# A change to a kernel

A Trainium2 kernel in Tile for eight cores. Each change is traced through the code before it is run; then its result is given, and at the end why.

## The inputs

From the reference program:

~~~python
D_MODEL = 1024
BATCH = 1
SEQ = 256
DEPTH = 1
ATTN_WIDTH = D_MODEL // 2
CONV_WIDTH = D_MODEL - ATTN_WIDTH
HEAD_DIM = 64
N_HEADS = ATTN_WIDTH // HEAD_DIM
CONV_GROUPS = 8
MOBA_BLOCK = 256
MOBA_TOPK = 3
QUERY_CHUNK = 32
CONV_K = 3
D_FF = 256 * math.ceil(8 * D_MODEL / 3 / 256)
IN_COLS = 3 * ATTN_WIDTH + 3 * CONV_WIDTH
RMS_EPS = 1e-6
NEG_BIG = -1e30
kernel_name = "hymba_moba_shortconv_convffn_adaln"
_first_inputs = setup_float32
_narrow_inputs = setup_float32
_drawn_inputs = setup_float32
def setup_float32(seed: int = 0) -> dict:
    key = jax.random.key(0)
    ks = jax.random.split(key, 20)
    f32 = jnp.float32
    def nrm(k, shape, scale):
        return jax.random.normal(k, shape, f32) * scale
    L = DEPTH
    return {
        "x": nrm(ks[0], (BATCH, SEQ, D_MODEL), 1.0),
        "c": nrm(ks[1], (BATCH, D_MODEL), 1.0),
        "w_ada": nrm(ks[2], (L, D_MODEL, 6 * D_MODEL), 0.5 * D_MODEL ** -0.5),
        "b_ada": nrm(ks[3], (L, 6 * D_MODEL), 0.01),
        "g_mix": 1.0 + nrm(ks[4], (L, D_MODEL), 0.02),
        "w_in": nrm(ks[5], (L, D_MODEL, IN_COLS), D_MODEL ** -0.5),
        "conv_w": nrm(ks[6], (L, CONV_K, CONV_WIDTH), CONV_K ** -0.5),
        "conv_b": nrm(ks[7], (L, CONV_WIDTH), 0.01),
        "g_attn_out": 1.0 + nrm(ks[8], (L, ATTN_WIDTH), 0.02),
        "g_conv_out": 1.0 + nrm(ks[9], (L, CONV_WIDTH), 0.02),
        "w_out": nrm(ks[10], (L, D_MODEL, D_MODEL), D_MODEL ** -0.5),
        "g_ffn": 1.0 + nrm(ks[11], (L, D_MODEL), 0.02),
        "w_up": nrm(ks[12], (L, D_MODEL, 2 * D_FF), D_MODEL ** -0.5),
        "ffn_conv_w": nrm(ks[13], (L, CONV_K, 2 * D_FF), CONV_K ** -0.5),
        "ffn_conv_b": nrm(ks[14], (L, 2 * D_FF), 0.01),
        "w_down": nrm(ks[15], (L, D_FF, D_MODEL), D_FF ** -0.5),
        "g_final": 1.0 + nrm(ks[16], (D_MODEL,), 0.02),
    }
def setup_float32(seed=0):
    import zlib
    import numpy as np
    out = dict(_first_inputs(seed))
    spreads = {}
    factors = {'b_ada': 3.99,
     'g_mix': 6.605,
     'conv_b': 64.0,
     'g_attn_out': 25.749,
     'g_conv_out': 25.562,
     'g_ffn': 8.0,
     'ffn_conv_b': 33.066,
     'g_final': 8.289}
    for name, (base, spread) in spreads.items():
        noise = np.random.default_rng([zlib.crc32(name.encode()), seed]).standard_normal(out[name].shape)
        drawn = base * np.exp(spread * noise) if base else spread * noise
        out[name] = __import__('jax').numpy.asarray(drawn.astype(out[name].dtype))
    for name, factor in factors.items():
        out[name] = (out[name] * factor).astype(out[name].dtype)
    return out
def setup_float32(seed=0):
    out = dict(_narrow_inputs(seed))
    wider = {'conv_b': 4.96, 'g_attn_out': 3.53, 'g_conv_out': 3.55, 'g_final': 3.28}
    for name, times in wider.items():
        mean = out[name].mean()
        out[name] = (mean + times * (out[name] - mean)).astype(out[name].dtype)
    return out
def setup_float32(seed=0):
    import zlib
    import numpy as np
    out = dict(_drawn_inputs(seed))
    spreads = {}
    factors = {}
    for name, (base, spread) in spreads.items():
        noise = np.random.default_rng([zlib.crc32(name.encode()), seed]).standard_normal(out[name].shape)
        drawn = base * np.exp(spread * noise) if base else spread * noise
        out[name] = __import__('jax').numpy.asarray(drawn.astype(out[name].dtype))
    for name, factor in factors.items():
        out[name] = (out[name] * factor).astype(out[name].dtype)
    return out
def setup_inputs():
    return {k: jnp.asarray(v).astype(jnp.bfloat16) for k, v in setup_float32(0).items()}
~~~

## The kernel

This version passes the check below. Parts that the changes do not touch are left out, as marked.

~~~python
import concourse.bass as bass
from concourse import mybir
ALL = ("core_a", "core_b", "hbm")
BF = mybir.dt.bfloat16
F32 = mybir.dt.float32
FR = mybir.dt.float32r
OP = mybir.AluOpType
AF = mybir.ActivationFunctionType
AX = mybir.AxisListType
EPS = 1e-6
NEG = -1e30
BIG = 40.0
def input_shard_spec():
    return {
        "c": (None, ALL),
        "w_ada": (None, ALL, None),
        "conv_w": (None, None, ALL),
        "conv_b": (None, ALL),
# ... lines 19 to 25 stand in the diff
    out = outs[0]
    with tc.sbuf_pool(name="sb", bufs=1) as sb, tc.psum_pool(name="ps", bufs=7) as ps:
        _body(tc, nc, ins, out, sb, ps)
def _body(tc, nc, ins, out, sb, ps):
    V, A, G, T, S = nc.vector, nc.scalar, nc.gpsimd, nc.tensor, nc.sync
    def tile(shape, dt, name):
        return sb.tile(shape, dt, name=name)
    def bank(dt=F32):
        n = 512 if dt == F32 else 1024
        return ps.tile([128, n], dt, name="bank", tag="bank")
    def after(later, earlier):
        tc.add_manual_dep(
            later.ins, earlier.ins.name,
            mybir.DependencyInfo(mybir.DependencyClass.Sync, mybir.DependencyReason.DATA),
            reason="load order",
        )
    e1 = tile([128, 8, 16], F32, "e1")
    e1b = tile([128, 8, 24], F32, "e1b")
    e1c = tile([128, 8, 8], F32, "e1c")
# ... lines 45 to 56 stand in the diff
        replica_groups=[list(range(8))],
        shared_outs=[b[:] for b in bufs],
        sems=len(bufs),
    ) as cc:
        with tc.manual_schedule():
            slot = iter(cc.sems)
            def send(dst, src, pattern, kind="repeat", **sizes):
                sem = next(slot)
                kw = {"sizes": sizes} if sizes else {}
                inc = cc.remote_dma_broadcast_einops(
                    dst[:], src, remote_sem=sem, **{kind: pattern}, **kw
                )
                cc.wait_inc(sem, inc, acquire=[dst[:]])
            cT = tile([128, 1], BF, "cT")
            S.dma_start(out=cT[:], in_=ins["c"][0, :].rearrange("(p o) -> p o", o=1))
            A.preload_act_table_set("natural_log_exp_and_others")
            wa1 = tile([128, 2048], BF, "wa1")
            for h in range(2):
                S.dma_start(out=wa1[:, 1024 * h : 1024 * h + 1024],
                            in_=ins["w_ada"][0, :, 1024 * h : 1024 * h + 1024])
            xt = tile([128, 2, 1024], BF, "xt")
            S.dma_start(out=xt[:, 0, :], in_=ins["x"][0, 0:128, :])
            rows = tile([64, 128], BF, "rows")
            S.dma_start(out=rows[0:48, :], in_=ins["b_ada"][0, :].rearrange("(j p) -> j p", p=128))
            S.dma_start(out=rows[48:56, :], in_=ins["g_mix"][0, :].rearrange("(j p) -> j p", p=128))
            S.dma_start(out=rows[56:64, :], in_=ins["g_ffn"][0, :].rearrange("(j p) -> j p", p=128))
            S.dma_start(out=xt[:, 1, :], in_=ins["x"][0, 128:256, :])
            pid = S.partition_id()
            in_v = ins["w_in"][0, :, :].rearrange("(k p) (j c) -> p k j c", p=128, c=512)
            wi = tile([128, 8, 6, 64], BF, "wi")
            def load_wi(slot_j, j):
                return S.dma_start(out=wi[:, :, slot_j, :], in_=in_v[:, :, j, bass.ds(pid * 64, 64)])
            onew = tile([128, 512], BF, "onew")
            V.memset(onew[:], 1.0)
            ones = onew[:, 0:128]
            eps = tile([128, 1], F32, "eps")
            V.memset(eps[:], EPS)
            mhalf = tile([128, 1], F32, "mhalf")
            V.memset(mhalf[:], -0.5)
            o512 = tile([128, 128], BF, "o512")
            V.memset(o512[:], 1.0 / 512)
            o16 = tile([128, 128], BF, "o16")
            V.memset(o16[:], 1.0 / 16)
            o1024 = tile([128, 128], BF, "o1024")
            V.memset(o1024[:], 1.0 / 1024)
# ... lines 102 to 104 left out
            V.tensor_copy(out=pc[hi, 0:2], in_=pcz[hi, :])
            rt = tile([128, 3, 2, 258], BF, "rt")
            frow = tile([8, 384], BF, "frow")
            V.memset(frow[:], 0.0)
            warm = ps.tile([128, 512], F32, name="warm", tag="warm", bufs=1)
            def fill(n):
                for _ in range(n):
                    T.matmul(warm[:], lhsT=ones, rhs=onew[:], start=True, stop=True)
            fill(7)
            gpid = G.partition_id()
            vpid = V.partition_id()
            ident = tile([128, 128], BF, "ident")
            G.affine_select(
                out=ident[:], in_=ones, pattern=[[-1, 128]], compare_op=OP.is_equal,
                fill=0.0, base=0, channel_multiplier=1,
            )
            slopes = tile([128, 8], F32, "slopes")
            for h in range(8):
                G.memset(slopes[:, h : h + 1], 2.0 ** -(h + 1))
            slope = tile([128, 1], F32, "slope")
            G.tensor_copy(out=slope[:], in_=slopes[:, bass.ds(gpid, 1)])
            dist = tile([128, 2, 256], F32, "dist")
            G.iota(dist[:], pattern=[[-128, 2], [1, 256]], base=0, channel_multiplier=-1,
                   allow_small_or_imprecise_dtypes=True)
            fw_v = ins["ffn_conv_w"][0, :, :].rearrange("k (h c) -> k h c", h=2)
            fb_v = ins["ffn_conv_b"][0, :].rearrange("(h c) -> h c", h=2)
            for h in range(2):
                G.dma_start(out=frow[3 * h : 3 * h + 3, 0:352], in_=fw_v[:, h, bass.ds(gpid * 352, 352)])
            G.dma_start(out=frow[6:8, 0:352], in_=fb_v[:, bass.ds(gpid * 352, 352)])
            sc = tile([128, 8], F32, "sc")
            V.tensor_scalar(out=sc[:, 0:1], in0=cT[:], scalar1=-1.0, scalar2=BIG, op0=OP.mult, op1=OP.min)
            A.activation(out=sc[:, 1:2], in_=sc[:, 0:1], func=AF.Exp)
            V.tensor_scalar(out=sc[:, 2:3], in0=sc[:, 1:2], scalar1=1.0, scalar2=None, op0=OP.add)
            V.reciprocal(out=sc[:, 3:4], in_=sc[:, 2:3])
            silc = tile([128, 2], BF, "silc")
            V.tensor_tensor(out=silc[:, 0:1], in0=sc[:, 3:4], in1=cT[:], op=OP.mult)
            V.scalar_tensor_tensor(out=silc[:, 1:2], in0=sc[:, 3:4], scalar=cT[:], in1=silc[:, 0:1],
                                   op0=OP.mult, op1=OP.subtract)
            bias = tile([128, 2, 256], BF, "bias")
            V.tensor_scalar(out=bias[:], in0=dist[:], scalar1=slope[:], scalar2=None, op0=OP.mult)
            def gemv_mm(w, n):
                p = bank()
                for j in range(n):
                    mm = T.matmul(p[:, 2 * j : 2 * j + 2], lhsT=w[:, 128 * j : 128 * j + 128], rhs=silc[:], start=True, stop=True)
                return p, mm
            def gemv_red(name, p, n):
                o = tile([128, n], F32, name)
                V.tensor_reduce(out=o[:], in_=p[:, 0 : 2 * n].rearrange("p (j o) -> p j o", o=2), axis=AX.X, op=OP.add)
                return o
            e1p, e1_ins = gemv_mm(wa1, 16)
            fill(1)
            e1s = gemv_red("e1s", e1p, 16)
            send(e1, e1s[:], "R p f -> S p R f")
            after(load_wi(0, 0), e1_ins)
            load_wi(1, 1)
            load_wi(2, 3)
            load_wi(3, 4)
            load_wi(4, 2)
            load_wi(5, 5)
            cw = tile([128, 5], BF, "cw")
# ... lines 165 to 175 stand in the diff
            wu = tile([128, 8, 2, 352], BF, "wu")
            def load_wu(i):
                k, h = 4 * (i % 2), 1 - i // 2
                return S.dma_start(out=wu[:, k : k + 4, h, :], in_=up_v[:, k : k + 4, h, bass.ds(pid * 352, 352)])
# ... lines 180 to 187 stand in the diff
            )
            fsq = tile([128, 2, 2], F32, "fsq")
            xsq = tile([128, 2, 1024], BF, "xsq")
            rsx = tile([128, 2], F32, "rsx")
            dx = tile([128, 2, 2, 128], BF, "dx")
            xTr = tile([128, 8, 256], FR, "xTr")
            fse = tile([128, 2], F32, "fse")
            def xsq_a(t):
                A.activation(out=xsq[:, t, 0:512], in_=xt[:, t, 0:512], func=AF.Square, accum_out=fsq[:, t, 0:1])
            def xsq_v(t):
                V.scalar_tensor_tensor(out=xsq[:, t, 512:1024], in0=xt[:, t, 512:1024], scalar=1.0, in1=xt[:, t, 512:1024],
                                       op0=OP.mult, op1=OP.mult, accum_out=fsq[:, t, 1:2])
                V.tensor_scalar(out=fse[:, t : t + 1], in0=fsq[:, t, 1:2], scalar1=1.0 / 1024, scalar2=EPS, op0=OP.mult, op1=OP.add)
            def xrs(t):
                A.activation(out=rsx[:, t : t + 1], in_=fsq[:, t, 0:1], func=AF.Ln, scale=1.0 / 1024, bias=fse[:, t : t + 1])
                A.activation(out=rsx[:, t : t + 1], in_=rsx[:, t : t + 1], func=AF.Exp, scale=-0.5)
            def xdiag(t):
                r = rsx[:, t : t + 1]
                V.tensor_scalar(out=dx[:, t, 0, :], in0=ident[:], scalar1=r, scalar2=None, op0=OP.mult)
                V.scalar_tensor_tensor(out=dx[:, t, 1, :], in0=ident[:], scalar=r, in1=dx[:, t, 0, :], op0=OP.mult, op1=OP.subtract)
            pts = {}
            def xtrans(t):
                for g in range(2):
                    p = pts[t, g] = bank()
                    for kk in range(4):
                        k = 4 * g + kk
                        for z in range(2):
                            T.matmul(p[:, 128 * kk : 128 * kk + 128], lhsT=xt[:, t, 128 * k : 128 * k + 128],
                                     rhs=dx[:, t, z, :], start=(z == 0), stop=(z == 1))
            def ev(t, g, eng):
                o = xTr[:, 4 * g : 4 * g + 4, 128 * t : 128 * t + 128]
                i = pts[t, g][:].rearrange("p (k q) -> p k q", q=128)
                (A.copy if eng is A else V.tensor_copy)(out=o, in_=i)
            psm = bank()
            T.matmul(psm[:, 0:64], lhsT=rows[:], rhs=ident[0:64, 0:64], start=True, stop=True)
            smt = tile([128, 64], F32, "smt")
            gmix, gffn = smt[:, 48:56], smt[:, 56:64]
            gm1 = tile([128, 8], F32, "gm1")
            fill(4)
            xsq_a(0)
            xsq_v(0)
            A.copy(out=smt[:], in_=psm[:, 0:64])
# ... lines 230 to 232 left out
            G.tensor_scalar(out=gm1[:], in0=smt[:, 8:16], scalar1=1.0, scalar2=None, op0=OP.add)
            G.tensor_tensor(out=gm1[:], in0=gm1[:], in1=gmix, op=OP.mult)
            m1 = tile([128, 8, 16], F32, "m1")
            G.tensor_tensor(out=m1[:, 0:4, :], in0=e1[:, 0:4, :], in1=e1[:, 4:8, :], op=OP.add)
            G.tensor_tensor(out=m1[:, 0:2, :], in0=m1[:, 0:2, :], in1=m1[:, 2:4, :], op=OP.add)
            G.tensor_tensor(out=m1[:, 0, :], in0=m1[:, 0, :], in1=m1[:, 1, :], op=OP.add)
            A1 = tile([128, 8], F32, "A1")
            G.tensor_tensor(out=A1[:], in0=m1[:, 0, 8:16], in1=gmix, op=OP.mult)
            G.tensor_tensor(out=A1[:], in0=A1[:], in1=gm1[:], op=OP.add)
            sh1 = tile([128, 8], F32, "sh1")
            G.tensor_tensor(out=sh1[:], in0=m1[:, 0, 0:8], in1=smt[:, 0:8], op=OP.add)
            sh1b = tile([128, 8], BF, "sh1b")
            G.tensor_copy(out=sh1b[:], in_=sh1[:])
            xdiag(0)
            xtrans(0)
            xrs(1)
            xdiag(1)
            ev(0, 0, A)
            ev(0, 1, V)
            xtrans(1)
            wsc = tile([128, 8, 128], FR, "wsc")
            hT = tile([128, 8, 256], BF, "hT")
            def scale_w(k, eng):
                i = wi[:, k, 0:2, :].rearrange("p j c -> p (j c)")
                if eng is A:
                    A.activation(out=wsc[:, k, :], in_=i, func=AF.Copy, scale=A1[:, k : k + 1])
                else:
                    eng.tensor_scalar(out=wsc[:, k, :], in0=i, scalar1=A1[:, k : k + 1], scalar2=None, op0=OP.mult)
            def scale_x(k, eng):
                a, b = A1[:, k : k + 1], sh1[:, k : k + 1]
                if eng is A:
                    A.activation(out=hT[:, k, :], in_=xTr[:, k, :], func=AF.Identity, scale=a, bias=b)
                else:
                    eng.tensor_scalar(out=hT[:, k, :], in0=xTr[:, k, :], scalar1=a, scalar2=b, op0=OP.mult, op1=OP.add)
            def stat(name, dst, w, sq, n, eng):
                p = bank()
                T.matmul(p[0:16, 0:n], lhsT=w, rhs=sq, start=True, stop=True)
                o = tile([16, n], BF, name)
                r = (A.copy if eng is A else V.tensor_copy)(out=o[:], in_=p[0:16, 0:n])
                send(dst, o[:], "R p f -> S (R p) f")
                return r
            for k in (0, 1, 7):
                scale_w(k, G)
            scale_w(2, A)
            ev(1, 0, A)
            for k in (5, 6):
                scale_w(k, V)
            ev(1, 1, V)
            for k in (3, 4):
                scale_w(k, A)
            psw = bank()
            swt = tile([128, 1], F32, "swt")
# ... lines 285 to 314 stand in the diff
            sm = tile([128, 2], F32, "sm")
            pe = tile([128, 2, 256], BF, "pe")
            dgs = tile([128, 2, 128], BF, "dgs")
            PT = tile([128, 2, 256], BF, "PT")
            pscore = []
            def score(t):
                n = 128 * (t + 1)
                p = bank()
                T.matmul(p[:, 0:n], lhsT=ident[:], rhs=bias[:, t, 0:n], start=True, stop=False)
                pscore.append(p)
            def score2(t):
                n = 128 * (t + 1)
                T.matmul(pscore[t][:, 0:n], lhsT=qr[:, 128 * t : 128 * t + 128], rhs=kr[:, 0:n], start=False, stop=True)
            def smax(t):
                V.tensor_reduce(out=nm[:, t : t + 1], in_=pscore[t][:, 0 : 128 * (t + 1)], axis=AX.X, op=OP.max, negate=True)
            def sexp(t):
                n = 128 * (t + 1)
                A.activation(out=pe[:, t, 0:n], in_=pscore[t][:, 0:n], func=AF.Exp, bias=nm[:, t : t + 1],
                             accum_out=sm[:, t : t + 1])
            def sdiag(t):
                V.reciprocal(out=sm[:, t : t + 1], in_=sm[:, t : t + 1])
                V.tensor_scalar(out=dgs[:, t, :], in0=ident[:], scalar1=sm[:, t : t + 1], scalar2=None, op0=OP.mult)
            def ptrans(t):
                p = bank()
                for b in range(t + 1):
# ... lines 340 to 348 stand in the diff
            score2(0)
            score2(1)
            smax(0)
            smax(1)
            fct = tile([128, 3, 8], F32, "fct")
            A.copy(out=fct[:].rearrange("p m c -> p (m c)"), in_=pft[:, 0:24])
            sexp(0)
            sexp(1)
            dgc = tile([128, 3, 64], FR, "dgc")
            for k in range(3):
                G.tensor_scalar(out=dgc[hi, k, :], in0=ident[hi, 64:128], scalar1=cf[hi, k : k + 1], scalar2=None, op0=OP.mult)
            dgw = tile([128, 3, 6, 128], BF, "dgw")
            for m in range(3):
                G.tensor_tensor(
                    out=dgw[:, m, :, :], in0=ident[:].unsqueeze(1).to_broadcast([128, 6, 128]),
                    in1=fct[:, m, 0:6].unsqueeze(2).to_broadcast([128, 6, 128]), op=OP.mult)
            puc = bank()
            for k in range(8):
                T.matmul(puc[:, 0:256], lhsT=wi[:, k, 2:4, :].rearrange("p j c -> p (j c)"), rhs=hT[:, k, :],
                         start=(k == 0), stop=(k == 7))
            pv = bank()
            for t in range(2):
                for k in range(8):
                    T.matmul(pv[:, 64 * t : 64 * t + 64], lhsT=hT[:, k, 128 * t : 128 * t + 128], rhs=wi[:, k, 4, :],
                             start=(k == 0), stop=(k == 7))
            sdiag(0)
            sdiag(1)
            ptrans(0)
            vt = tile([128, 2, 64], BF, "vt")
            A.copy(out=vt[:].rearrange("p t d -> p (t d)"), in_=pv[:, 0:128])
            ptrans(1)
            uu = tile([128, 256], F32, "uu")
# ... lines 381 to 387 stand in the diff
                    T.matmul(pbg[hi, 0:256], lhsT=wi[:, k, 5, :], rhs=hT[:, k, :], start=(k == 0), stop=(k == 7))
            bg(range(2))
            pa = bank()
            for t in range(2):
# ... lines 392 to 401 stand in the diff
            e1bs = gemv_red("e1bs", e1bp, 24)
            send(e1b, e1bs[:], "R p f -> S p R f")
            tcc = tile([128, 256], F32, "tcc")
            A.activation(out=tcc[hi, :], in_=pcc[hi, 0:256], func=AF.Identity, bias=cf[hi, 3:4])
            sqa = tile([64, 256], BF, "sqa")
            A.activation(out=sqa[:], in_=pa[lo, 0:256], func=AF.Square)
            yc = tile([128, 256], F32, "yc")
            V.tensor_tensor(out=yc[hi, :], in0=pbg[hi, 0:256], in1=tcc[hi, :], op=OP.mult)
            mixc = tile([128, 256], BF, "mixc")
            V.tensor_scalar(out=mixc[hi, :], in0=yc[hi, :], scalar1=cf[hi, 4:5], scalar2=None, op0=OP.mult)
            send(emc, mixc[hi, :], "R (p s) f -> S (R p) s f", p=16, s=4)
            stat("ssa", esa, o512[lo, 0:16], sqa[:], 256, V)
            sqc = tile([128, 256], BF, "sqc")
            A.activation(out=sqc[hi, :], in_=yc[hi, :], func=AF.Square)
            for t in range(2):
                T.matmul(pft[:, 128 + 128 * t : 256 + 128 * t], lhsT=xo[:, t, :], rhs=ident[:], start=True, stop=True)
            ssc_ins = stat("ssc", esc, o512[hi, 0:16], sqc[hi, :], 256, A)
            xTo = tile([128, 256], F32, "xTo")
# ... lines 420 to 426 stand in the diff
                r = tile([128, nt], F32, name)
                A.activation(out=r[:], in_=p[:, 0:nt], func=AF.Ln, bias=eps[:])
                A.activation(out=r[:], in_=r[:], func=AF.Exp, scale=-0.5)
                return r
            def wout(e, b):
                p = bank()
                for s in range(4):
# ... lines 434 to 455 stand in the diff
            gt1 = tile([128, 1], F32, "gt1")
            V.tensor_copy(out=gt1[:], in_=m2[:, bass.ds(vpid, 1)])
            sh2 = m2[:, 8:16]
            A2 = tile([128, 8], F32, "A2")
# ... lines 460 to 490 stand in the diff
                if eng is A:
                    A.activation(out=h2[:, t, k, 0:128], in_=ex[t][:, k, :], func=AF.Copy, scale=a)
                else:
                    eng.tensor_scalar(out=h2[:, t, k, 0:128], in0=ex[t][:, k, :], scalar1=a, scalar2=None, op0=OP.mult)
            def up(t, m, h):
                n = msz[m]
                r = slice(0, n)
# ... lines 498 to 504 stand in the diff
                    V.tensor_scalar(out=rt[r, m, h, 0:2], in0=p[0:n, 128:129].to_broadcast([n, 2]), scalar1=-1.0, scalar2=None,
                                    op0=OP.mult)
                    V.scalar_tensor_tensor(out=bb[r, m, h : h + 1], in0=p[0:n, 128:129], scalar=fcs[r, m, h : h + 1],
                                           in1=fcb[r, m, h : h + 1], op0=OP.mult, op1=OP.add)
            def conv(t, m):
                n = msz[m]
                r = slice(0, n)
                p = pcv[t, m] = bank()
                for h in (1, 0):
                    for k in range(3):
                        T.matmul(p[0:n, 128 * h : 128 * h + 128], lhsT=dgw[r, m, 3 * h + k, 0:n],
                                 rhs=rt[r, m, h, 128 * t + k : 128 * t + k + 128], start=(k == 0), stop=(k == 2))
            def gate(t, m):
                n = msz[m]
                r = slice(0, n)
                p = pcv[t, m]
                th = tile([128, 128], F32, f"th{t}{m}")
                hg = tile([128, 128], F32, f"hg{t}{m}")
                A.activation(out=hg[r, :], in_=p[0:n, 128:256], func=AF.Identity, scale=0.5, bias=bb[r, m, 1:2])
# ... lines 524 to 546 stand in the diff
            for k in range(8):
# ... lines 548 to 562 stand in the diff
                up(1, m, 1)
            up(0, 0, 0)
            up(0, 1, 0)
            conv(0, 0)
            gate(0, 0)
# ... lines 568 to 620 stand in the diff
~~~

## The check

Each version is built for the chip and then run in the instruction-level simulator with its race detector on. The run must end, and the outputs must be finite and agree with the reference within bounds. A version can fail by a data race, a semaphore race, a deadlock, NaN or inf, wrong values, a read of memory that it has not written, or a refusal by the build. The simulator fills memory that was never written with NaN and refuses most reads of bytes that still belong to an earlier tile. Tile gives a tile its slot at its first write; tiles of one tag take their slots in the order in which the code first writes them, while other ready work may be reordered; a deadlock over slots is found when the kernel is built.

## Change 1, to the kernel above

~~~diff
--- before.py
+++ after.py
@@ -19,7 +19,8 @@
         "g_attn_out": (None, ALL),
         "g_conv_out": (None, ALL),
         "w_out": (None, None, ALL),
-        "w_down": (None, ALL, None),
+        "w_down": (None, None, ALL),
+        "g_final": (ALL,),
     }
 def kernel(tc, ins, outs):
     nc = tc.nc
@@ -45,12 +46,12 @@
     ema = tile([128, 4, 256], BF, "ema")
     emc = tile([128, 4, 256], BF, "emc")
     ex = [tile([128, 8, 128], BF, f"ex{t}") for t in range(2)]
-    ey = [tile([128, 8, 128], BF, f"ey{t}") for t in range(2)]
-    ef = [tile([128, 8, 128], BF, f"ef{t}") for t in range(2)]
+    ef = [tile([128, 8, 130], BF, f"ef{t}") for t in range(2)]
     esa = tile([128, 256], BF, "esa")
     esc = tile([128, 256], BF, "esc")
+    ea = [[tile([n, 8, 128], BF, f"ea{t}{m}") for m, n in enumerate((128, 128, 96))] for t in range(2)]
     esx = [tile([128, 128], BF, f"esx{t}") for t in range(2)]
-    bufs = [e1, e1b, e1c, ema, emc, *ex, *ey, *ef, esa, esc, *esx]
+    bufs = [e1, e1b, e1c, ema, emc, *ex, *ea[0], *ea[1], *ef, esa, esc, *esx]
     msz = [128, 128, 96]
     lo, hi = slice(0, 64), slice(64, 128)
     with tc.collective(
@@ -165,11 +166,11 @@
             S.dma_start(out=cw[hi, 0:3], in_=ins["conv_w"][0, :, :].rearrange("k p -> p k"))
             S.dma_start(out=cw[hi, 3:4], in_=ins["conv_b"][0, :].rearrange("(p o) -> p o", o=1))
             S.dma_start(out=cw[hi, 4:5], in_=ins["g_conv_out"][0, :].rearrange("(p o) -> p o", o=1))
+            ga = tile([64, 1], BF, "ga")
+            S.dma_start(out=ga[:], in_=ins["g_attn_out"][0, :].rearrange("(p o) -> p o", o=1))
             wa2 = tile([128, 4096], BF, "wa2")
             S.dma_start(out=wa2[:, 0:1536], in_=ins["w_ada"][0, :, 2048:3584])
             S.dma_start(out=wa2[:, 1536:3072], in_=ins["w_ada"][0, :, 3584:5120])
-            ga = tile([64, 1], BF, "ga")
-            S.dma_start(out=ga[:], in_=ins["g_attn_out"][0, :].rearrange("(p o) -> p o", o=1))
             wo = tile([128, 2, 4, 128], BF, "wo")
             S.dma_start(out=wo[:], in_=ins["w_out"][0, :, :].rearrange("(b p s) c -> p b s c", b=2, s=4))
             up_v = ins["w_up"][0, :, :].rearrange("(k p) (h c) -> p k h c", p=128, h=2)
@@ -180,8 +181,9 @@
             load_wu(0)
             load_wu(1)
             S.dma_start(out=wa2[:, 3072:4096], in_=ins["w_ada"][0, :, 5120:6144])
-            wd = tile([128, 3, 1024], BF, "wd")
-            grow = tile([8, 128], BF, "grow")
+            wd = tile([128, 8, 2, 128], BF, "wd")
+            wd2 = tile([96, 8, 128], BF, "wd2")
+            grow = tile([128, 128], BF, "grow")
             G.affine_select(
                 out=bias[:], in_=bias[:], pattern=[[128, 2], [-1, 256]], compare_op=OP.is_ge,
                 fill=NEG, base=0, channel_multiplier=1,
@@ -285,30 +287,25 @@
             for k in range(8):
                 T.matmul(psw[:, 0:1], lhsT=wi[:, k, 0:2, :].rearrange("p j c -> p (j c)"), rhs=sh1b[:, k : k + 1],
                          start=(k == 0), stop=(k == 7))
-            pqk = [bank(), bank()]
-            for t in range(2):
-                for n, k in enumerate((2, 0, 1, 3, 7, 5, 6, 4)):
-                    T.matmul(pqk[t][:, 0:128], lhsT=wsc[:, k, :], rhs=xTr[:, k, 128 * t : 128 * t + 128],
-                             start=(n == 0), stop=(n == 7))
+            pqk = bank()
+            for n, k in enumerate((2, 0, 1, 3, 7, 5, 6, 4)):
+                T.matmul(pqk[:, 0:256], lhsT=wsc[:, k, :], rhs=xTr[:, k, :], start=(n == 0), stop=(n == 7))
             qr = tile([64, 256], FR, "qr")
             kr = tile([64, 256], FR, "kr")
-            def qk(t):
-                tok = slice(128 * t, 128 * t + 128)
-                V.tensor_scalar(out=qr[:, tok], in0=pqk[t][lo, 0:128], scalar1=swt[lo, :], scalar2=0.125, op0=OP.add, op1=OP.mult)
-                A.activation(out=kr[:, tok], in_=pqk[t][hi, 0:128], func=AF.Identity, bias=swt[hi, :])
             for k in (5, 6, 7):
                 scale_x(k, G)
             A.copy(out=swt[:], in_=psw[:, 0:1])
             scale_x(0, A)
             cf = tile([128, 5], F32, "cf")
             gaf = tile([64, 1], F32, "gaf")
-            qk(0)
             scale_x(3, V)
-            qk(1)
+            V.tensor_scalar(out=qr[:], in0=pqk[lo, 0:256], scalar1=swt[lo, :], scalar2=0.125, op0=OP.add, op1=OP.mult)
+            V.tensor_scalar(out=kr[:], in0=pqk[hi, 0:256], scalar1=swt[hi, :], scalar2=None, op0=OP.add)
             scale_x(1, A)
+            scale_x(2, A)
+            V.tensor_copy(out=cf[hi, :], in_=cw[hi, :])
+            V.tensor_copy(out=gaf[:], in_=ga[:])
             scale_x(4, V)
-            V.tensor_copy(out=cf[hi, :], in_=cw[hi, :])
-            scale_x(2, V)
             xo = tile([128, 2, 128], BF, "xo")
             G.tensor_copy(out=xo[:], in_=xt[:, :, bass.ds(gpid * 128, 128)])
             nm = tile([128, 2], F32, "nm")
@@ -340,9 +337,11 @@
                     T.matmul(p[:, 128 * b : 128 * b + 128], lhsT=pe[:, t, 128 * b : 128 * b + 128], rhs=dgs[:, t, :],
                              start=True, stop=True)
                 (V.tensor_copy if t else A.copy)(out=PT[:, t, 0 : 128 * (t + 1)], in_=p[:, 0 : 128 * (t + 1)])
+            def chan(m):
+                return bass.ds(m, 128, 2) if m < 2 else slice(256, 384)
             pft = bank()
             for m in range(3):
-                T.matmul(pft[:, 8 * m : 8 * m + 8], lhsT=frow[:, 128 * m : 128 * m + 128], rhs=ident[0:8, 0:8],
+                T.matmul(pft[:, 8 * m : 8 * m + 8], lhsT=frow[:, chan(m)], rhs=ident[0:8, 0:8],
                          start=True, stop=True)
             score(0)
             score(1)
@@ -381,7 +380,6 @@
             A.copy(out=uu[hi, :], in_=puc[lo, 0:256])
             e1bp, _ = gemv_mm(wa2, 24)
             V.tensor_tensor(out=pc[hi, 2:258], in0=puc[hi, 0:256], in1=uu[hi, :], op=OP.mult)
-            V.tensor_copy(out=gaf[:], in_=ga[:])
             pbg = bank()
             def bg(ks):
                 for k in ks:
@@ -392,10 +390,12 @@
                 for b in range(t + 1):
                     T.matmul(pa[0:64, 128 * t : 128 * t + 128], lhsT=vt[:, b, :], rhs=PT[:, t, 128 * b : 128 * b + 128],
                              start=(b == 0), stop=(b == t))
+            bg(range(2, 6))
             pcc = bank()
             for k in range(3):
                 T.matmul(pcc[hi, 0:256], lhsT=dgc[hi, k, :], rhs=pc[hi, k : k + 256], start=(k == 0), stop=(k == 2))
-            bg(range(2, 8))
+            bg(range(6, 8))
+            fill(2)
             mixa = tile([64, 256], BF, "mixa")
             V.tensor_scalar(out=mixa[:], in0=pa[lo, 0:256], scalar1=gaf[:], scalar2=None, op0=OP.mult)
             send(ema, mixa[:], "R (p s) f -> S (R p) s f", p=16, s=4)
@@ -420,7 +420,6 @@
             A.copy(out=xTo[:], in_=pft[:, 128:384])
             after(load_wu(2), ssc_ins)
             load_wu(3)
-            S.dma_start(out=grow[:], in_=ins["g_final"][:].rearrange("(q f) -> q f", f=128))
             def rs_rows(name, e, nt):
                 p = bank()
                 T.matmul(p[:, 0:nt], lhsT=o16[:], rhs=e[:], start=True, stop=True)
@@ -434,22 +433,18 @@
                     T.matmul(p[:, 0:256], lhsT=wo[:, b, s, :], rhs=e[:, s, :], start=(s == 0), stop=(s == 3))
                 return p
             pwa = wout(ema, 0)
-            rsa = rs_rows("rsa", esa, 256)
-            rsc = rs_rows("rsc", esc, 256)
+            pst = bank()
+            T.matmul(pst[:, 0:256], lhsT=o16[:], rhs=esa[:], start=True, stop=True)
+            T.matmul(pst[:, 256:512], lhsT=o16[:], rhs=esc[:], start=True, stop=True)
             pwc = wout(emc, 1)
-            blk = tile([128, 128], F32, "blk")
-            G.memset(blk[:], 1.0 / 1024)
-            bv = blk[:].rearrange("p (a b) -> p a b", b=8)
-            G.affine_select(out=bv, in_=bv, pattern=[[-8, 16], [0, 8]], compare_op=OP.is_ge, fill=0.0, base=0,
-                            channel_multiplier=1)
-            G.affine_select(out=bv, in_=bv, pattern=[[8, 16], [0, 8]], compare_op=OP.is_ge, fill=0.0, base=7,
-                            channel_multiplier=-1)
-            rep8 = tile([8, 16, 8], BF, "rep8")
-            G.tensor_copy(out=rep8[:], in_=ident[0:8, 0:8].unsqueeze(1).to_broadcast([8, 16, 8]))
+            rsm = tile([128, 2, 256], F32, "rsm")
+            pst_v = pst[:].rearrange("p (b t) -> p b t", b=2)
+            for t in range(2):
+                tok = slice(128 * t, 128 * t + 128)
+                A.activation(out=rsm[:, :, tok], in_=pst_v[:, :, tok], func=AF.Ln, bias=eps[:])
+                A.activation(out=rsm[:, :, tok], in_=rsm[:, :, tok], func=AF.Exp, scale=-0.5)
             e1cp, _ = gemv_mm(wa2[:, 3072:4096], 8)
-            e1cs = gemv_red("e1cs", e1cp, 8)
-            fill(6)
-            send(e1c, e1cs[:], "R p f -> S p R f")
+            fill(4)
             m2 = tile([128, 24], F32, "m2")
             V.tensor_reduce(out=m2[:], in_=e1b[:].rearrange("p r c -> p c r"), axis=AX.X, op=OP.add)
             V.tensor_tensor(out=m2[:], in0=m2[:], in1=smt[:, 16:40], op=OP.add)
@@ -460,31 +455,38 @@
             V.scalar_tensor_tensor(out=A2[:], in0=m2[:, 16:24], scalar=1.0, in1=gffn, op0=OP.add, op1=OP.mult)
             h2 = tile([128, 2, 8, 130], BF, "h2")
             G.tensor_copy(out=h2[:, 0, :, 128:129], in_=sh2.unsqueeze(2))
+            x1 = []
+            for t in range(2):
+                tok = slice(128 * t, 128 * t + 128)
+                ta = tile([128, 128], F32, f"ta{t}")
+                V.scalar_tensor_tensor(out=ta[:], in0=pwa[:, tok], scalar=gt1[:], in1=rsm[:, 0, tok], op0=OP.mult, op1=OP.mult)
+                tcv = tile([128, 128], F32, f"tcv{t}")
+                V.scalar_tensor_tensor(out=tcv[:], in0=pwc[:, tok], scalar=gt1[:], in1=rsm[:, 1, tok], op0=OP.mult, op1=OP.mult)
+                V.tensor_tensor(out=ta[:], in0=ta[:], in1=xTo[:, tok], op=OP.add)
+                x1.append(tile([128, 128], BF, f"x1{t}"))
+                V.tensor_tensor(out=x1[t][:], in0=tcv[:], in1=ta[:], op=OP.add)
+                send(ex[t], x1[t][:], "R p f -> S p R f")
+                sq = tile([128, 128], BF, f"sqx{t}")
+                A.activation(out=sq[:], in_=x1[t][:], func=AF.Square)
+                ssx_ins = stat(f"ssx{t}", esx[t], o1024[:, 0:16], sq[:], 128, A)
+                fill(2)
+            e1cs = gemv_red("e1cs", e1cp, 8)
+            send(e1c, e1cs[:], "R p f -> S p R f")
+            wd_v = ins["w_down"][0, :, :].rearrange("(r q) c -> r q c", r=8)
+            wd_dma = S.dma_start(out=wd[:].rearrange("p r s c -> p r (s c)"),
+                                 in_=wd_v[:, 0:256, :].rearrange("r (p s) c -> p r (s c)", s=2))
+            after(wd_dma, ssx_ins)
+            S.dma_start(out=wd2[:], in_=wd_v[:, 256:352, :].rearrange("r p c -> p r c"))
+            S.dma_start(out=grow[:], in_=ins["g_final"][:].partition_broadcast(128))
             bb = tile([128, 3, 2], F32, "bb")
             fcb = tile([128, 3, 2], F32, "fcb")
-            V.tensor_copy(out=fcb[:], in_=fct[:, :, 6:8])
-            V.tensor_scalar(out=fcb[:, :, 1:2], in0=fcb[:, :, 1:2], scalar1=0.5, scalar2=None, op0=OP.mult)
+            G.tensor_copy(out=fcb[:], in_=fct[:, :, 6:8])
+            G.tensor_scalar(out=fcb[:, :, 1:2], in0=fcb[:, :, 1:2], scalar1=0.5, scalar2=None, op0=OP.mult)
             fcs = tile([128, 3, 2], F32, "fcs")
-            V.tensor_reduce(out=fcs[:], in_=fct[:, :, 0:6].rearrange("p m (h k) -> p m h k", k=3), axis=AX.X, op=OP.add)
-            V.tensor_scalar(out=fcs[:, :, 1:2], in0=fcs[:, :, 1:2], scalar1=0.5, scalar2=None, op0=OP.mult)
-            ta = tile([128, 256], F32, "ta")
-            V.scalar_tensor_tensor(out=ta[:], in0=pwa[:, 0:256], scalar=gt1[:], in1=rsa[:], op0=OP.mult, op1=OP.mult)
-            for t in range(2):
-                tok = slice(128 * t, 128 * t + 128)
-                tcv = tile([128, 128], F32, f"tcv{t}")
-                V.scalar_tensor_tensor(out=tcv[:], in0=pwc[:, tok], scalar=gt1[:], in1=rsc[:, tok], op0=OP.mult, op1=OP.mult)
-                V.tensor_tensor(out=ta[:, tok], in0=ta[:, tok], in1=xTo[:, tok], op=OP.add)
-                x1 = tile([128, 128], BF, f"x1{t}")
-                x1_ins = V.tensor_tensor(out=x1[:], in0=tcv[:], in1=ta[:, tok], op=OP.add)
-                send(ex[t], x1[:], "R p f -> S p R f")
-                sq = tile([128, 128], BF, f"sqx{t}")
-                A.activation(out=sq[:], in_=x1[:], func=AF.Square)
-                ssx_ins = stat(f"ssx{t}", esx[t], o1024[:, 0:16], sq[:], 128, A)
-                fill(3)
-            wd_dma = S.dma_start(out=wd[:, 0:2, :], in_=ins["w_down"][0, 0:256, :].rearrange("(m p) c -> p m c", p=128))
-            after(wd_dma, ssx_ins)
-            S.dma_start(out=wd[0:96, 2, :], in_=ins["w_down"][0, 256:352, :])
-            act = tile([128, 3, 256], BF, "act")
+            fc6 = fct[:, :, 0:6].rearrange("p m (h k) -> p m h k", k=3)
+            G.tensor_tensor(out=fcs[:], in0=fc6[:, :, :, 0], in1=fc6[:, :, :, 1], op=OP.add)
+            G.tensor_tensor(out=fcs[:], in0=fcs[:], in1=fc6[:, :, :, 2], op=OP.add)
+            G.tensor_scalar(out=fcs[:, :, 1:2], in0=fcs[:, :, 1:2], scalar1=0.5, scalar2=None, op0=OP.mult)
             pcv, rs2 = {}, {}
             def mod2(t, k, eng):
                 a = A2[:, k : k + 1]
@@ -498,7 +500,7 @@
                 p = bank()
                 w = 129 - t
                 for k in range(8):
-                    T.matmul(p[0:n, 0:w], lhsT=wu[:, k, h, 128 * m : 128 * m + n], rhs=h2[:, t, k, 0:w],
+                    T.matmul(p[0:n, 0:w], lhsT=wu[:, k, h, chan(m) if m < 2 else slice(256, 352)], rhs=h2[:, t, k, 0:w],
                              start=(k == 0), stop=(k == 7))
                 V.tensor_tensor(out=rt[r, m, h, 2 + 128 * t : 130 + 128 * t], in0=p[0:n, 0:128], in1=rs2[t][r, :], op=OP.mult)
                 if t == 0:
@@ -524,23 +526,36 @@
                 A.activation(out=th[r, :], in_=p[0:n, 128:256], func=AF.Tanh, scale=0.5, bias=bb[r, m, 1:2])
                 V.scalar_tensor_tensor(out=hg[r, :], in0=p[0:n, 0:128], scalar=bb[r, m, 0:1], in1=hg[r, :],
                                        op0=OP.add, op1=OP.mult)
-                V.scalar_tensor_tensor(out=act[r, m, 128 * t : 128 * t + 128], in0=th[r, :], scalar=1.0, in1=hg[r, :],
-                                       op0=OP.add, op1=OP.mult)
+                act = tile([128, 128], BF, f"act{t}{m}")
+                V.scalar_tensor_tensor(out=act[r, :], in0=th[r, :], scalar=1.0, in1=hg[r, :], op0=OP.add, op1=OP.mult)
+                send(ea[t][m], act[r, :], "R p f -> S p R f")
             py = {}
-            def down(t, ms):
+            def down(t, m):
+                if m == 0:
+                    py[t] = bank()
+                for r in range(8):
+                    T.matmul(py[t][:, 0:128], lhsT=ea[t][m][:, r, :], rhs=wd[:, r, m, :] if m < 2 else wd2[:, r, :],
+                             start=(m == 0 and r == 0), stop=(m == 2 and r == 7))
+            def final(t):
                 tok = slice(128 * t, 128 * t + 128)
-                if ms[0] == 0:
-                    py[t] = [bank(), bank()]
-                for m in ms:
-                    n = msz[m]
-                    for c in range(2):
-                        T.matmul(py[t][c][:], lhsT=act[0:n, m, tok], rhs=wd[0:n, m, 512 * c : 512 * c + 512],
-                                 start=(m == 0), stop=(m == 2))
-                if ms[-1] == 2:
-                    yp = tile([128, 1024], BF, f"yp{t}")
-                    V.tensor_copy(out=yp[:, 0:512], in_=py[t][0][:])
-                    A.copy(out=yp[:, 512:1024], in_=py[t][1][:])
-                    send(ey[t], yp[:], "R (S t) (q f) -> S (t q) R f", "rearrange", t=16, q=8)
+                x2 = tile([128, 128], F32, f"x2{t}")
+                V.tensor_tensor(out=x2[:], in0=py[t][:, 0:128], in1=gr[:, 0:128], op=OP.mult)
+                V.tensor_tensor(out=x2[:], in0=x2[:], in1=gr[:, 128 + 128 * t : 256 + 128 * t], op=OP.add)
+                fo = tile([128, 130], BF, f"fo{t}")
+                sj = tile([128, 128], BF, f"sj{t}")
+                A.activation(out=sj[:], in_=x2[:], func=AF.Square, accum_out=fo[:, 128:130].bitcast(F32))
+                V.tensor_tensor(out=fo[:, 0:128], in0=x2[:], in1=grow[:], op=OP.mult)
+                send(ef[t], fo[:], "R p f -> S p R f")
+            def finish(t):
+                st = tile([128, 2], F32, f"st{t}")
+                V.tensor_reduce(out=st[:, 0:1], in_=ef[t][:, :, 128:130].bitcast(F32).rearrange("p r o -> p (r o)"),
+                                axis=AX.X, op=OP.add)
+                A.activation(out=st[:, 1:2], in_=st[:, 0:1], func=AF.Ln, scale=1.0 / 1024, bias=eps[:])
+                A.activation(out=st[:, 1:2], in_=st[:, 1:2], func=AF.Exp, scale=-0.5)
+                o = tile([128, 8, 128], BF, f"o{t}")
+                V.tensor_scalar(out=o[:, 0:5, :], in0=ef[t][:, 0:5, 0:128], scalar1=st[:, 1:2], scalar2=None, op0=OP.mult)
+                A.activation(out=o[:, 5:8, :], in_=ef[t][:, 5:8, 0:128], func=AF.Copy, scale=st[:, 1:2])
+                S.dma_start(out=out[0, 128 * t : 128 * t + 128, :], in_=o[:].rearrange("p r f -> p (r f)"))
             for k in range(8):
                 mod2(0, k, A if k in (2, 5) else V)
             rs2[0] = rs_rows("rs20", esx[0], 128)
@@ -548,15 +563,6 @@
                 mod2(1, k, G if k > 4 else V)
             for m in range(3):
                 up(0, m, 1)
-            m3 = tile([128, 8], F32, "m3")
-            V.tensor_reduce(out=m3[:], in_=e1c[:].rearrange("p r c -> p c r"), axis=AX.X, op=OP.add)
-            V.tensor_tensor(out=m3[:], in0=m3[:], in1=smt[:, 40:48], op=OP.add)
-            xs = []
-            for t in range(2):
-                xs.append(tile([128, 16, 8], BF, f"xs{t}"))
-                G.tensor_copy(out=xs[t][:], in_=ex[t][:, :, bass.ds(gpid * 16, 16)].rearrange("p k t -> p t k"))
-            g2r = tile([128, 16, 8], BF, "g2r")
-            G.tensor_copy(out=g2r[:], in_=m3[:].unsqueeze(1).to_broadcast([128, 16, 8]))
             rs2[1] = rs_rows("rs21", esx[1], 128)
             A.preload_act_table_set("exp_and_others")
             for m in range(3):
@@ -568,53 +574,36 @@
             up(0, 2, 0)
             conv(0, 1)
             gate(0, 1)
+            m3 = tile([128, 8], F32, "m3")
+            V.tensor_reduce(out=m3[:], in_=e1c[:].rearrange("p r c -> p c r"), axis=AX.X, op=OP.add)
+            V.tensor_tensor(out=m3[:], in0=m3[:], in1=smt[:, 40:48], op=OP.add)
+            g2b = tile([128, 128], BF, "g2b")
+            V.tensor_copy(out=g2b[:], in_=m3[:, bass.ds(vpid, 1)].to_broadcast([128, 128]))
             pgg = bank()
-            T.matmul(pgg[:, 0:128], lhsT=g2r[:].rearrange("p t q -> p (t q)"), rhs=ident[:], start=True, stop=True)
-            T.matmul(pgg[:, 128:256], lhsT=rep8[:].rearrange("p t q -> p (t q)"), rhs=grow[:], start=True, stop=True)
+            T.matmul(pgg[:, 0:128], lhsT=g2b[:], rhs=ident[:], start=True, stop=True)
             for t in range(2):
-                T.matmul(pgg[:, 256 + 128 * t : 384 + 128 * t], lhsT=xs[t][:].rearrange("p t k -> p (t k)"), rhs=ident[:],
-                         start=True, stop=True)
-            ggf = tile([128, 512], F32, "ggf")
-            A.copy(out=ggf[:], in_=pgg[:])
-            xres = ggf[:, 256:512]
+                T.matmul(pgg[:, 128 + 128 * t : 256 + 128 * t], lhsT=x1[t][:], rhs=ident[:], start=True, stop=True)
+            gr = tile([128, 384], F32, "gr")
+            A.copy(out=gr[:], in_=pgg[:, 0:384])
             up(1, 0, 0)
             conv(0, 2)
             gate(0, 2)
             up(1, 1, 0)
             conv(1, 0)
             gate(1, 0)
+            down(0, 0)
             up(1, 2, 0)
             conv(1, 1)
             gate(1, 1)
-            down(0, (0, 1))
+            down(0, 1)
             conv(1, 2)
             gate(1, 2)
-            down(0, (2,))
-            down(1, (0, 1, 2))
             A.preload_act_table_set("natural_log_exp_and_others")
-            for t in range(2):
-                px = bank()
-                for r in range(8):
-                    T.matmul(px[:, 0:128], lhsT=ident[:], rhs=ey[t][:, r, :], start=(r == 0), stop=(r == 7))
-                x2 = tile([128, 128], F32, f"x2{t}")
-                V.tensor_tensor(out=x2[:], in0=px[:, 0:128], in1=ggf[:, 0:128], op=OP.mult)
-                V.tensor_tensor(out=x2[:], in0=x2[:], in1=xres[:, 128 * t : 128 * t + 128], op=OP.add)
-                sj = tile([128, 128], BF, f"sj{t}")
-                fs = tile([128, 1], F32, f"fs{t}")
-                V.scalar_tensor_tensor(out=sj[:], in0=x2[:], scalar=1.0, in1=x2[:], op0=OP.mult, op1=OP.mult, accum_out=fs[:])
-                pf = bank()
-                T.matmul(pf[:, 0:1], lhsT=blk[:], rhs=fs[:], start=True, stop=True)
-                fr = tile([128, 1], F32, f"fr{t}")
-                if t == 0:
-                    V.tensor_scalar(out=fr[:], in0=pf[:, 0:1], scalar1=EPS, scalar2=None, op0=OP.add)
-                    G.tensor_tensor(out=fr[:], in0=fr[:], in1=mhalf[:], op=OP.pow)
-                else:
-                    A.activation(out=fr[:], in_=pf[:, 0:1], func=AF.Ln, bias=eps[:])
-                    A.activation(out=fr[:], in_=fr[:], func=AF.Exp, scale=-0.5)
-                fo = tile([128, 128], BF, f"fo{t}")
-                fo_ins = V.scalar_tensor_tensor(out=fo[:], in0=x2[:], scalar=fr[:], in1=ggf[:, 128:256], op0=OP.mult, op1=OP.mult)
-                send(ef[t], fo[:], "R (t q) f -> S (R t) q f", t=16, q=8)
-            for t in range(2):
-                st = S.dma_start(out=out[0, 128 * t : 128 * t + 128, :], in_=ef[t][:].rearrange("p q f -> p (q f)"))
-                if t == 0:
-                    after(st, fo_ins)
+            down(0, 2)
+            final(0)
+            down(1, 0)
+            down(1, 1)
+            finish(0)
+            down(1, 2)
+            final(1)
+            finish(1)
~~~

### Trace

1. The diff, hunk by hunk.
 - Shards: `w_down` is split on columns (2816 x 128 per core) and `g_final` is split (128 per core).
 - Buffers: `ey` goes, `ef` becomes `[128, 8, 130]`, six `ea` tiles arrive, `bufs` changes.
 - Loads: `ga` moves earlier; `wd`, `wd2`, `grow` get new shapes.
 - QK: one bank `pqk` for 256 tokens; `kr` moves to the Vector engine; `scale_x(2)` moves to A; `gaf` is copied earlier.
 - `chan(m)` gives strided FFN channels in `frow` and `wu`.
 - `bg` is split 2/4/2, with a `fill(2)`.
 - `pst` and `rsm` replace `rsa` and `rsc`; `blk`, `rep8` go.
 - The x1 loop moves up, the `e1c` send moves below it, the `w_down` loads follow; `fcb` and `fcs` move to G.
 - `act` is sent per (t, m); `down` is rewritten, `final` and `finish` are new; `g2b`, `gr` replace `g2r`, `ggf`.

2. Semaphore slots. `slot = iter(cc.sems)` with `sems=len(bufs)`. Does the count of sends match? `bufs`: e1, e1b, e1c, ema, emc = 5; ex 2, ea 6, ef 2, esa, esc, esx 2, total 19. Sends: e1, e1b, emc, ema, ssa, ssc = 6; ex0, ssx0, ex1, ssx1 = 10; e1c = 11; six gates = 17; two finals = 19. Each send takes its own semaphore and writes its own destination once, so no increment can meet another's wait.

3. Channel matching. D_FF = 256*11 = 2816, or 352 per core. `chan(0)` is 0,2,...,254, `chan(1)` is 1,3,...,255, and m=2 is 256..351. So partition p of `ea[t][m]`, slice r, holds channel 352r+2p+m for m < 2, and channel 352r+256+p for m=2. The load `"r (p s) c -> p r (s c)", s=2` puts row 352r+2p+s in `wd[p, r, s, :]`. First trip (p=0, m=0): row 352r; last (p=127, m=1): row 352r+255. `wd2[p, r]` is row 352r+256+p, p up to 95. All agree. Taps and biases use the same `chan` through `frow`, where columns 352..383 are zeroed by `V.memset(frow[:], 0.0)`. The `wu` index ends at 255 or 352, inside 352.

4. Unwritten partitions at m=2. Is any of `act` rows 96..127 read? The write is `act[r, :]` with r = 0:96, the send source is `act[r, :]`, and `ea[t][2]` has 96 partitions. `wd2` also has 96, so contraction sizes agree and no unwritten byte is touched.

5. QK. `pqk[:, 0:256]` is 1 KiB of one bank, one group, start at n=0, stop at n=7, k running over all eight. The Vector engine reads `pqk[lo]` and `pqk[hi]` with `swt`, written by A from `psw`. Each instruction has one PSUM tensor and a pointer scalar in SBUF, which the Trainium skill's PSUM page permits. The output starts at partition 0 while `pqk[hi]` starts at 64; does that meet the Vector hang clause? That clause needs two SBUF tensor inputs, absent here. `scale_x` covers 5,6,7 on G, 0,1,2 on A, 3,4 on V: all of `hT`. `gaf` is copied after `ga`'s load, a tracked dependency.

6. `bg` split: `pbg[hi]` opens at k=0 and closes at k=7; the matmuls in between go to `pa`, `pcc`, `warm`, each its own bank. The accumulated bits are untouched.

7. `pst`: two matmuls with start in one bank, columns 0:256 and 256:512. The second clears bits of the first. Does anything accumulate afterwards onto 0:256? No; both are single matmuls, and data survive a clearing. `rsm[:, b, tok]` is written by Ln then Exp per half, before the x1 reads. `ta` and `tcv` then reproduce the old sums.

8. Bank slots (7 plus `warm`). At the x1 loop: pwa, pst, pwc, e1cp and one stat bank, 5. Around scores: pft, two scores, puc, pv, 5. Later: pft, e1bp, pbg, pa, pcc, 5. At the end: py[0] opens at `down(0, 0)`, with up, conv banks and `pgg` drained by `gr`; py[1] opens after `final(0)` in the text. No first write depends on a reader that sits behind it.

9. Waits across cores. T in `down(0, 0)` needs `ea[0][0]` from every core; each core sends it after `gate(0, 0)`, which precedes `down(0, 0)`. `finish(0)` on V needs every `final(0)`, which needs `down(0, 2)`, earlier still. `final(1)` after it depends on `down(1, *)`, whose gates come before. The x1 send precedes the `e1c` send, and `m3` is read far later. No cycle appears. `after(wd_dma, ssx_ins)` waits on an A copy that needs no later S load.

10. The packed statistic. `fo[:, 128:130].bitcast(F32)` starts at byte 256, a multiple of 4; in `ef` the pitch is 260 bytes = 65 words, so r=7 reads byte 7*260+256 = 2076, aligned. The skill's SBUF page asks only element alignment. The send of all 130 columns follows the A accumulator and the V product: both write the same tile, so the send depends on both. The copy is bf16 to bf16, with no cast, so the word's halves arrive as raw bits. `"p r o -> p (r o)"` merges a dimension of size 1, giving eight words at step 65; whether the builder merges unequal steps there is not shown, though size 1 makes it well formed.

11. Final arithmetic. `g2b` holds gate m3[p, vpid] along each row; its product with the identity gives out[i, j] = gate[j], the core's own 128 channels. `x1[t]` transposed gives [token, channel]. `py[t]` is [token, channel] too. `grow` is the core's `g_final` on every partition. Sum over r of the eight squares over 1024 is the full mean. Output columns `p (r f)` are channel 128r+f. The order is right, and down-projection sums are now fp32.

12. Tables and removed names. Tanh gates all precede `A.preload_act_table_set("natural_log_exp_and_others")`; Square and Copy are used afterwards with Ln and Exp. `rs_rows` stays for rs20, rs21. No printed line still reads `rsa`, `ggf`, `blk`, `xs` or `x1_ins`. G works on `fct`, in SBUF, not PSUM.

13. Weighing. No race, unmatched semaphore, slot cycle or layout mismatch followed from the lines. The riskiest new access is the fp32 word inside the bf16 `ef`; the even pitch of 130 and the tracked write through `accum_out=fo[:, 128:130].bitcast(F32)` before `send(ef[t], fo[:], ...)` close it. The remaining doubt is builder handling of that view. The forecast is a pass.

Verdict before the run: it passes the check (chance of passing: 80 in 100).

### Result

The version produced NaN or inf.

~~~text
concourse.bass_interp.WorkerFailure: Worker process crashed during simulation: 1 (exit code 1), 3 (exit code 1), 7 (exit code 1)
Worker 1 raised bass_rust.NonfiniteError: fo0_919 has 1 nan elements, 0.006009615384615385%
(The other workers' errors are in this exception's `raised`, and on stderr.)
~~~

## Trying a fix

The message names `fo0` and one NaN element at 0.006009615384615385%, which is 1 of 16640 = 128 * 130: one bf16 element of `fo[0]`. A NaN in `x2` would spoil that partition's product and its sum too, so more than one element. The changed line `accum_out=fo[:, 128:130].bitcast(F32)` writes an fp32 sum over two bf16 elements, and `send(ef[t], fo[:], ...)` reads them as bf16. The low half holds arbitrary mantissa bits; where its eight exponent bits are all ones it is a bf16 NaN or inf, about one partition in 256. A repair can send finite bf16 values without losing the sum's precision. A rounded sum in column 128 and its residual in column 129 do so in the same send; `finish` then adds both columns. No other printed send carries a bitcast.

~~~diff
--- before.py
+++ after.py
@@ -544,11 +544,15 @@
                 fo = tile([128, 130], BF, f"fo{t}")
                 sj = tile([128, 128], BF, f"sj{t}")
-                A.activation(out=sj[:], in_=x2[:], func=AF.Square, accum_out=fo[:, 128:130].bitcast(F32))
+                fs = tile([128, 1], F32, f"fs{t}")
+                A.activation(out=sj[:], in_=x2[:], func=AF.Square, accum_out=fs[:])
+                V.tensor_copy(out=fo[:, 128:129], in_=fs[:])
+                V.tensor_tensor(out=fo[:, 129:130], in0=fs[:], in1=fo[:, 128:129], op=OP.subtract)
                 V.tensor_tensor(out=fo[:, 0:128], in0=x2[:], in1=grow[:], op=OP.mult)
                 send(ef[t], fo[:], "R p f -> S p R f")
             def finish(t):
                 st = tile([128, 2], F32, f"st{t}")
-                V.tensor_reduce(out=st[:, 0:1], in_=ef[t][:, :, 128:130].bitcast(F32).rearrange("p r o -> p (r o)"),
-                                axis=AX.X, op=OP.add)
+                sr = tile([128, 8], F32, f"sr{t}")
+                V.tensor_reduce(out=sr[:], in_=ef[t][:, :, 128:130], axis=AX.X, op=OP.add)
+                V.tensor_reduce(out=st[:, 0:1], in_=sr[:], axis=AX.X, op=OP.add)
                 A.activation(out=st[:, 1:2], in_=st[:, 0:1], func=AF.Ln, scale=1.0 / 1024, bias=eps[:])
                 A.activation(out=st[:, 1:2], in_=st[:, 1:2], func=AF.Exp, scale=-0.5)
~~~

Both sent statistic columns are now ordinary finite bf16 numbers, and their sum keeps about 16 significant bits, ample for the bf16 output. The send count, the shape of `ef` and the bank order stay as they were. `fs` and `sr` add 36 bytes per partition before padding, against an unprinted space total. The first run stopped at `fo0`, so a fault in `finish` or in the second half may still be hidden; a pass is likely. Chance of passing: 87 in 100.

The patched version was refused by the build.

~~~text
(Matmult: I-486)Source Kernel "test_kernel:timed_kernel"File "kernel.py",line 396 [INTERNAL_ERROR] [NCC_IXCG864] ISA check failed - Please open a support ticket at https:/issues/new. You may also be able to obtain more information using the 'XLA_IR_DEBUG' and 'XLA_HLO_DEBUG' environment variables.
~~~

### A second try, on top of the first

The NaN report is gone and a build refusal now shows; whether the NaN hid it, the message does not settle. It gives `Matmult`, I-486, and line 396, which by the diff's numbering is `T.matmul(pcc[hi, 0:256], lhsT=dgc[hi, k, :], ...)`. `dgc` is `FR`, and this is the only printed `FR` matmul whose operands and output all lie in `hi`. Its text is unchanged; the change moved `bg(range(2, 6))` in front of it and altered the bank sequence by joining `pqk`. The text names no failing field, so the float32r form in the upper half, in that new place, is only the likely cause. A repair needs an encoding the build accepts: reading `dgc` and `pc` (definition left out, likely `FR`) as `F32`, and the order that passed before, supply it without touching the channel layout or the sends.

~~~diff
--- before.py
+++ after.py
@@ -391,9 +391,9 @@
                     T.matmul(pa[0:64, 128 * t : 128 * t + 128], lhsT=vt[:, b, :], rhs=PT[:, t, 128 * b : 128 * b + 128],
                              start=(b == 0), stop=(b == t))
-            bg(range(2, 6))
             pcc = bank()
             for k in range(3):
-                T.matmul(pcc[hi, 0:256], lhsT=dgc[hi, k, :], rhs=pc[hi, k : k + 256], start=(k == 0), stop=(k == 2))
-            bg(range(6, 8))
+                T.matmul(pcc[hi, 0:256], lhsT=dgc[hi, k, :].bitcast(F32), rhs=pc[hi, k : k + 256].bitcast(F32),
+                         start=(k == 0), stop=(k == 2))
+            bg(range(2, 8))
             fill(2)
             mixa = tile([64, 256], BF, "mixa")
~~~

Plain fp32 operands avoid the float32r form, and the matmuls around `pcc` stand in their earlier order, so a rule tied to either no longer applies. The bytes, the sums and the count of banks are unchanged, and the split statistic stays. The refused field is unknown: a cause in the bank's address would survive, and the build may also dislike another matmul, such as the strided `wu` weights. That doubt keeps the chance moderate. Chance of passing: 50 in 100.

The patched version passed the check.

The patched version passes, so the finite pair removes the NaN that the checker reported. That pair only quiets the check, since the packed word carried the right sum; no version was run on a chip. It gives up the bf16 work queued before `pcc` and the float32r form there; neither was tested alone. "The message does not settle" is wrong: the check builds first and Change 1 ran, so the refusal came with try 1's patch, and try 2's cause was a guess. "36 bytes" is per `t`: 72 in all.

## Why change 1 failed

Here finiteness was judged in bf16, the dtype in which the send reads `fo[:]`; that comes from the message's percentage, one of 128 * 130 elements. Before the change the statistic stayed in the fp32 tiles `fs` and `fr`, and the send of `fo` carried only finite bf16 products.

On a chip only the checker objects to the packed word: the send converts no dtype, and `finish` reads the same bytes as fp32.

For the refusal the message gives a failed ISA check and no field, so no rule follows. By the check's own order Change 1 had already been built with the float32r `pcc` matmul behind `bg(range(2, 6))`. Neither that form nor that place is therefore refused by itself. What try 1's edits, all far below line 396, altered in its encoding is not shown. The last patch changed form and order together and was accepted; which of them mattered stays open.

The trace in hindsight. Step 10 reached the right place and stopped early. It wrote "The copy is bf16 to bf16, with no cast, so the word's halves arrive as raw bits" and tested only alignment, pitch, the order of the send after its two writers, and the rearrange. It never asked what value the low half has as bf16, although the stated check lists NaN or inf among its failures. Over 2048 such words, at 254 NaN patterns in 65536, about eight hits are to be expected.

Step 13 named this very access as the riskiest, then closed it by "the even pitch of 130 and the tracked write", neither of which bears on the value of a half-word. Recounted, the other figures hold: 19 buffers and 19 sends, byte 2076 for r=7, and 352 channels per core. The steps on data order and waits are not contradicted by the runs. Step 6 has one harmless slip: `fill(2)` stands after `bg(range(6, 8))`, so no `warm` matmul falls between the first and last matmuls of `pbg`; only those of `pa` and `pcc` do. The build refusal gives no ground against the trace, since it came with the first try's patch.

To carry over. When a change packs an fp32 value into a bf16 tile through `bitcast`, ask what its low sixteen bits read as in the tile's own dtype, since a finiteness check may judge them there. Sending the value as a rounded bf16 number and its bf16 residual avoids that.
